# A change to a kernel

A Trainium2 kernel in raw Bass. Each change is traced through the code before it is run; then its result is given, and at the end why.

## The inputs

From the reference program:

~~~python
D_MODEL = 1024
BATCH = 1
SEQ = 256
DEPTH = 2
N_MIXERS = 2
N_RWKV_LAYERS = (DEPTH + 1) // 2
N_GMLP_LAYERS = DEPTH // 2
N_MEM = 256
RWKV_HEAD = 64
RWKV_HEADS = D_MODEL // RWKV_HEAD
LORA_DECAY = 64
LORA_AAA = 64
LORA_GATE = 160
GN_EPS = 64e-5
GMLP_CHUNK = 128
GMLP_WIDTH = 2 * D_MODEL
GMLP_GROUP_DIM = 128
GMLP_GROUPS = GMLP_WIDTH // GMLP_GROUP_DIM
XATTN_HEADS = 4
XATTN_HEAD_DIM = D_MODEL // XATTN_HEADS
D_FF = 2816
RMS_EPS = 1e-6
N_A_LAYERS = DEPTH // 2
N_B_LAYERS = DEPTH - N_A_LAYERS
A_HEADS = 8
A_KEY_DIM = 128
A_VAL_DIM = D_MODEL // A_HEADS
A_FORGET_DIM = A_HEADS * A_KEY_DIM
A_VAL_WIDTH = A_HEADS * A_VAL_DIM
A_IN_WIDTH = 2 * A_FORGET_DIM + 2 * A_VAL_WIDTH
A_CHUNK = 64
B_WINDOWS = (128, 512, 2048)
B_DILATIONS = (1, 4, 16)
B_GROUPS = 3
B_HEADS = 16
B_HEAD_DIM = D_MODEL // B_HEADS
B_QKV_WIDTH = B_GROUPS * B_HEADS * B_HEAD_DIM
B_BLOCK = 128
NUM_BUCKETS = 32
MAX_DISTANCE = 2048
EPS = 1e-6
_drawn_inputs = setup_inputs
def setup_inputs(seed=0):
    out = dict(first_inputs(seed))
    for name, value in second_inputs(seed + 1).items():
        if name != "x":
            out[name + "_2"] = value
    return out
def setup_inputs(seed=0):
    import zlib
    import numpy as np
    out = dict(_drawn_inputs(seed))
    spreads = {}
    factors = {'mem_norm': 4.624,
     'xattn_norm': 7.285,
     'rwkv_w1': 3.633,
     'rwkv_w2': 3.595,
     'rwkv_k_k': 2.846,
     'rwkv_ln_b': 6.795,
     'gmlp_v_norm': 5.664,
     'k_gain_2': 4.108,
     'b_q_gain_2': 3.857}
    for name, (base, spread) in spreads.items():
        noise = np.random.default_rng([zlib.crc32(name.encode()), seed]).standard_normal(out[name].shape)
        drawn = base * np.exp(spread * noise) if base else spread * noise
        out[name] = __import__('jax').numpy.asarray(drawn.astype(out[name].dtype))
    for name, factor in factors.items():
        out[name] = (out[name] * factor).astype(out[name].dtype)
    return out
~~~

## The kernel

This version passes the check below. Parts that the changes do not touch are left out, as marked.

~~~python
from contextlib import ExitStack
import math
import numpy as np
import concourse.bass as bass
from concourse import mybir
F32 = mybir.dt.float32
F32R = mybir.dt.float32r
I32 = mybir.dt.int32
ALU = mybir.AluOpType
ACT = mybir.ActivationFunctionType
AX = mybir.AxisListType
P = 128
T = 256
D = 1024
NC = D // P
# ... lines 16 to 19 left out
EPS = 1e-6
KB = 1024
class Steps:
    def __init__(self, sem, counts):
        self.sem, self.counts, self.n = sem, counts, 0
    def done(self, ins, label):
        ins.then_inc(self.sem, 1)
        self.n += 1
        self.counts[label] = self.n
    def wait(self, eng, label):
        eng.wait_ge(self.sem, self.counts.get(label, 1))
class Stage:
    def __init__(self, name, tiles, per_tile, width):
        self.name, self.tiles, self.per_tile, self.width = name, tiles, per_tile, width
# ... lines 34 to 37 left out
    at, out = 0, {}
# ... lines 39 to 52 left out
CHUNK = 64
HEAD = 64
# ... lines 55 to 61 left out
    same = r // CHUNK == c // CHUNK
    m = {"identity": r == c, "ones": r + c >= 0, "head_ones": same,
         "strict": same & (r < c), "incl": same & (r <= c), "causal": r <= c}
    for lv in range(6):
# ... lines 66 to 71 left out
def column_masks():
    low = (np.arange(P) < CHUNK).astype(np.float32)
    cols = [low, 1 - low, -low, low - 1, np.full(P, EPS), np.full(P, 64e-5), np.ones(P),
# ... lines 75 to 77 left out
LOW, HIGH, NEG_LOW, NEG_HIGH, C_EPS, C_GN_EPS, C_ONE, LOW_SCALED, HIGH_SCALED, ONE_HOT = range(10)
MASKS = ["identity", "ones", "head_ones", "strict", "incl", "causal"] + [f"pair{lv}" for lv in range(7)] + ["pair0_lower", "reset"]
# ... lines 80 to 116 left out
    seen, out = set(), []
# ... lines 118 to 126 left out
    for s, nxt in zip(out, out[1:] + [None]):
# ... lines 128 to 151 left out
def bcast(ap, n):
    return ap.unsqueeze(1).broadcast_to([P, n, ap.shape[-1]])
class Resources:
    def __init__(self, nc, ctx, io, counts):
# ... lines 156 to 169 left out
        self.cols = sb("cols", [P, ONE_HOT + 15])
        self.masks = sb("masks", [P, len(MASKS), P])
# ... lines 172 to 190 left out
        self.bank = [ctx.enter_context(nc.psum_tensor(f"bank{b}", [P, 512], F32)) for b in range(8)]
        self.ident, self.ones, self.head_ones = self.mask("identity"), self.mask("ones"), self.mask("head_ones")
# ... lines 193 to 210 left out
        self.mixer_loads = sem("mixer_loads")
# ... lines 212 to 214 left out
        self.pe_done = Steps(sem("mixer_products"), counts.setdefault("mixer_products", {}))
        self.act_done = Steps(sem("mixer_activations"), counts.setdefault("mixer_activations", {}))
        self.dve_done = Steps(sem("mixer_vectors"), counts.setdefault("mixer_vectors", {}))
        self.pool_done = Steps(sem("mixer_pool"), counts.setdefault("mixer_pool", {}))
        self.loads_before = 0
    def at(self, name, offset, shape, dt=F32):
        size = 4 * int(np.prod(shape[1:]))
        assert offset + size <= self.limit, (name, offset, size, self.limit)
        return self.nc.alloc_sbuf_tensor_at(name, shape, dt, offset=self.base + offset)
    def mask(self, name, n=1):
        i = MASKS.index(name)
        return self.masks[:, i, :] if n == 1 else self.masks[:, i:i + n, :]
    def v1(self, name, c):
        return self.vec[:, COL[name] + c:COL[name] + c + 1]
    def col(self, i):
        return self.cols[:, i:i + 1]
class Shared:
    def __init__(self, k, blocks):
        self.k, self.blocks = k, blocks
        self.stages, self.n_slabs, self.rows = plan(blocks)
# ... lines 235 to 238 left out
    def act_hi(self, act, s, q, width, turn):
# ... lines 240 to 245 left out
        act.activation(k.hi[:, q, :w], k.raw[:, q, :w], ACT.Copy).then_inc(k.hi_ready, 1)
# ... lines 247 to 275 left out
    def pe_slab(self, pe, s, bank, moving, ready=None, chunks=range(NC), first=True, whole=True, spare=3):
# ... lines 277 to 291 left out
    def keys_hi(self, act, c):
        k = self.k
        act.activation(k.Kh[:, c, :], k.X[:, c, :], ACT.Copy, scale=k.v1("kv_norm", c)).then_inc(k.kv_hi, 1)
# ... lines 295 to 383 left out
    def prep(self, eng, e, src, gain, c, split=True, square=True, wait=None):
        k = self.k
        ns, nq = self.split_n[e] + c, self.square_n[e] + c
        if e == "act":
            if wait:
                wait(c)
            if split:
                eng.activation(k.Hh[:, c, :], src[:, c, :], ACT.Copy, scale=k.v1(gain, c)).then_inc(k.h_hi, 1)
# ... lines 392 to 434 left out
    def dve_resid(self, dve, st, coef, gain, keys=False):
# ... lines 436 to 440 left out
        for c in range(NC):
            s = st.base + c * st.per_tile
            dve.wait_ge(k.slab_used, s + st.per_tile)
            dve.scalar_tensor_tensor(k.X[:, c, :], k.bank[s % RING][:, :T], coef, k.X[:, c, :],
                                     ALU.mult, ALU.add).then_inc(k.banks_freed, st.per_tile)
# ... lines 446 to 456 left out
    def norm(self, eng, e, then=None):
# ... lines 458 to 464 left out
        elif e == "act":
# ... lines 466 to 468 left out
            eng.activation(k.STD[:], k.bank[4][:, :T], ACT.Sqrt, bias=k.col(C_EPS), scale=1.0 / D).then_inc(k.std_ready, 1)
# ... lines 470 to 475 left out
class FeedForward:
    def __init__(self, sh, name, order, nxt, keys_next=False, keys_now=False):
# ... lines 478 to 483 left out
        done = 2 + FC * self.n
# ... lines 485 to 487 left out
    def act(self, act):
# ... lines 489 to 492 left out
        def body(i, ahead):
            for j in range(2):
# ... lines 495 to 503 left out
                act.activation(k.Ah[:, bass.ds(m, 1), :].rearrange("p a t -> p (a t)"), k.act32[:, j, :],
                               ACT.Copy).then_inc(k.ah_ready, 1)
# ... lines 506 to 542 left out
        self.VT = k.at("mem_vt", k.A0 + 8 * KB, [P, NC, T])
# ... lines 544 to 599 left out
        self.E = k.at(n + "E", a + 24 * KB, [P, 2, 2, T])
# ... lines 601 to 700 left out
class GatedMlp:
# ... lines 702 to 709 left out
        self.VT = k.at("gVT", a + 32 * KB, [P, 2 * self.G, P])
# ... lines 711 to 717 left out
        self.loads = 32 + k.loads_before
# ... lines 719 to 753 left out
    def act(self, act):
        sh, k, st = self.sh, self.k, self.uv
        act.dma_start(self.WS[:], k.io["ws"]).then_inc(k.mixer_loads, 16)
        act.dma_start(self.BS[:], k.io["bs"].partition_broadcast(P)).then_inc(k.mixer_loads, 16)
# ... lines 758 to 769 left out
        k.act_done.done(act.activation(k.STD[:], k.bank[4][:, :T], ACT.Sqrt, bias=k.col(C_EPS),
                                       scale=1.0 / (2 * D)), "g.std")
# ... lines 772 to 779 left out
    def dve(self, dve):
        sh, k, st = self.sh, self.k, self.uv
        sh.norm(dve, "dve")
        dve.wait_ge(k.mixer_loads, self.loads)
        causal = bcast(k.mask("causal"), self.G)
        k.dve_done.done(dve.tensor_tensor(self.WS[:], self.WS[:], causal, ALU.mult), "g.ws")
        sh.dve_project(dve, st, lambda i, q: self.TMP[:, q, :],
                       before=lambda i, q: dve.wait_ge(k.gelu_done, RING * i + q + 1))
# ... lines 788 to 793 left out
        for b in range(8):
            k.pe_done.wait(dve, f"g.sv{b}")
            ps = k.bank[4 + b % 4][:].rearrange("p (g c t) -> p g c t", g=2, c=2)
# ... lines 797 to 827 left out
class Hgrn2:
# ... lines 829 to 834 left out
        self.Q, self.CUM, self.K, self.V, self.G = (big(n, a + 8 * KB * j) for j, n in enumerate(("Q", "CUM", "K", "V", "G")))
        self.VT = k.at("hVT", a + 40 * KB, [P, 2, D])
        self.Y = big("Y", a + 48 * KB)
        self.LV = [big("LV0", a + 56 * KB), big("LV1", a + 64 * KB), big("LV2", 16 * KB)]
        self.S = k.at("hS", 24 * KB, [P, 2 * self.H, P])
# ... lines 840 to 843 left out
        self.LEVELS = [6, 5, 4, 3, 2, 1, 0]
    def pe(self, pe):
# ... lines 846 to 858 left out
        def gram(label, left, right, count):
            nonlocal n
            for b in range(count // 4):
                bank = 4 * (n % 2) + b
                if n >= 2:
                    k.dve_done.wait(pe, f"h.take{n - 2}.{b}")
                elif n == 1:
                    k.act_done.wait(pe, f"h.vt{b}")
                else:
                    pe.wait_ge(k.banks_freed, RING + sh.stage["hgrn_g"].base + NC)
                for j in range(4):
                    ins = pe.matmul(k.bank[bank][:, j * P:(j + 1) * P], left(4 * b + j), right(4 * b + j),
                                    start=True, stop=True)
                k.pe_done.done(ins, f"h.gram{n}.{b}")
            n += 1
        for lv in self.LEVELS:
# ... lines 875 to 915 left out
    def act(self, act):
# ... lines 917 to 956 left out
        for b in range(4):
            k.pe_done.wait(act, f"h.o{b}")
            sl = slice(2 * b, 2 * b + 2)
            ps = k.bank[4 + b][:].rearrange("p (h t) -> p h t", h=2)
# ... lines 961 to 969 left out
    def dve(self, dve):
        sh, k, H, C = self.sh, self.k, self.H, self.C
        def d(ins, label):
            k.dve_done.done(ins, label)
            k.dve_done.wait(dve, label)
# ... lines 975 to 990 left out
        def subtract(n, lv):
            b = 1 << lv
            a, cum = view(self.LV[n % 3], b), view(self.CUM, b)
            if n >= 3:
                k.pe_done.wait(dve, f"h.gram{n - 3}.3")
# ... lines 996 to 1004 left out
        def take(n, name):
            for b in range(4):
                k.pe_done.wait(dve, f"h.gram{n}.{b}")
                ps = k.bank[4 * (n % 2) + b][:].rearrange("p (u t) -> p u t", u=4)
# ... lines 1009 to 1037 left out
        for n, lv in enumerate(L):
# ... lines 1039 to 1045 left out
        k.pe_done.wait(dve, f"h.gram{n - 2}.3")
# ... lines 1047 to 1053 left out
        for b in range(2):
            k.pe_done.wait(dve, f"h.gram{n + 1}.{b}")
            ps = k.bank[4 * ((n + 1) % 2) + b][:].rearrange("p (u t) -> p u t", u=4)
# ... lines 1057 to 1077 left out
class Dilated:
# ... lines 1079 to 1085 left out
        self.K = [k.at(f"dK{z}", a + 3 * z * KB, [P, GROUPS, T]) for z in range(2)]
# ... lines 1087 to 1091 left out
        self.VT = k.at("dVT", a + 24 * KB, [P, 2, GROUPS, P])
        self.S = k.at("dS", a + 27 * KB, [P, 2, 9, P])
# ... lines 1094 to 1098 left out
        self.B = [k.at(f"dB{z}", (86 + 6 * z) * KB, [P, 2, GROUPS, T]) for z in range(2)]
# ... lines 1100 to 1106 left out
        self.loads = 32 + k.loads_before
# ... lines 1108 to 1121 left out
    def pe(self, pe):
# ... lines 1123 to 1125 left out
        for c in range(NC):
            for i, (x, g) in enumerate(self.ORDER):
# ... lines 1128 to 1134 left out
                if c == 0 and i == 0:
                    pe.wait_ge(k.mixer_loads, self.loads)
# ... lines 1137 to 1161 left out
        sh.pe_slab(pe, s, k.bank[0], moving, ready, chunks=range(last - 1), whole=False)
# ... lines 1163 to 1257 left out
    def act(self, act):
        sh, k = self.sh, self.k
        d = lambda ins, label: k.act_done.done(ins, label)
        act.dma_start(self.BT[:], k.io["bias_table"]).then_inc(k.mixer_loads, 16)
        act.dma_start(self.BL[:], k.io["bias_rows"]).then_inc(k.mixer_loads, 16)
# ... lines 1263 to 1309 left out
    def act_load(self, act, c):
        k = self.k
        if c >= 2:
            k.dve_done.wait(act, f"d.add{2 * (c - 2) + 1}")
        for e in range(2):
            src = bass.AP(self.bias.tensor, (2 * c + e) * REACH, [[1, P], [16 * REACH, GROUPS], [1, T]])
            act.dma_start(self.B[c % 2][:, e], src).then_inc(k.pair_loaded[c % 2], 16)
    def act_key_scales(self, act, c):
# ... lines 1318 to 1320 left out
        k.act_done.done(act.activation(self.RK[:, :2, :].rearrange("p g t -> p (g t)"), k.bank[7][:], ACT.Ln, bias=eps,
                                       scale=1.0 / HEAD), f"d.lk{c}")
# ... lines 1323 to 1331 left out
        k.act_done.done(act.activation(r, r, ACT.Exp, scale=-0.5), f"d.rq{c}")
# ... lines 1333 to 1410 left out
    def dve_bias(self, dve, u):
# ... lines 1412 to 1415 left out
        s, B, R = self.S[:, e], self.B[c % 2][:, e], self.RQ[:, c % 2]
# ... lines 1417 to 1423 left out
        k.dve_done.wait(dve, f"d.add{u}")
# ... lines 1425 to 1444 left out
class Rwkv7:
    DECAY = math.exp(-0.5)
    LEVELS = 5
    def __init__(self, sh, name, nxt):
# ... lines 1449 to 1458 left out
        self.R, self.K, self.V, self.SIG, self.A, self.G = (big(n, kb) for n, kb in
            (("R", 72), ("K", 80), ("V", 48), ("SIG", 88), ("A", 96), ("G", 56)))
# ... lines 1461 to 1465 left out
        self.W2 = k.at("rW2", 32 * KB, [P, D])
        self.A2 = k.at("rA2", 36 * KB, [P, D])
        self.G2 = k.at("rG2", 40 * KB, [P, 2, D])
        self.KN, self.TA, self.SQ = big("KN", 104), big("TA", 0), big("SQ", 8)
        self.CS, self.PP, self.BV, self.PI = big("CS", 16), big("PP", 24), big("BV", 64), big("PI", 72)
        self.TOH = k.at("rTOH", 112 * KB, [16, NC, P])
        self.S16 = k.at("rS16", 116 * KB, [16, T])
        self.AR = k.at("rAR", 0, [P, NC, 2, 2, P])
        self.BK = k.at("rBK", 16 * KB, [P, NC, 2, 2, T])
# ... lines 1475 to 1486 stand in the diff
        self.TOH2 = k.at("rTOH2", 88 * KB, [16, NC, P])
        self.S16b = k.at("rS16b", 92 * KB, [16, T])
        self.Oh, self.Ol = big("Oh", 96, F32R), big("Ol", 104, F32R)
        self.loads = [k.loads_before + 16 * n for n in (8, 9, 10)]
        k.loads_before += 16 * 10
    def pe(self, pe):
# ... lines 1493 to 1499 left out
        pe.wait_ge(k.mixer_loads, self.loads[0])
        pe.wait_ge(k.rstd_ready, sh.norm_n["pe"])
        for x, w, bank, cols, src in (("w", self.W1, 5, slice(0, 64), self.XW), ("a", self.A1, 6, slice(0, 64), self.XA),
                                      ("g", self.G1, 7, slice(0, 128), self.XG), ("h", self.G1, 4, slice(128, 160), self.XG)):
# ... lines 1504 to 1509 left out
        for n in range(12):
            kind, pair = "wag"[n // 4], n % 4
            k.act_done.wait(pe, "r.t" + kind)
# ... lines 1513 to 1534 left out
        pe.wait_ge(k.mixer_loads, self.loads[1])
# ... lines 1536 to 1539 left out
                ins = pe.matmul(k.bank[4 + b][:, j * T:(j + 1) * T], self.TOH[:, 2 * b + j, :], self.S16[:], start=True, stop=True)
            k.pe_done.done(ins, f"r.rb{b}")
        for b in range(4):
            for j in range(2):
                ins = pe.matmul(k.bank[b][:, j * T:(j + 1) * T], k.head_ones, self.BV[:, 2 * b + j, :], start=True, stop=True)
            k.pe_done.done(ins, f"r.bs{b}")
# ... lines 1546 to 1558 stand in the diff
        for j in (1, 2):
            for c in range(NC):
                k.dve_done.wait(pe, f"r.u{c}" if j == 1 else f"r.z1{c}")
                if j == 1:
                    k.pool_done.wait(pe, f"r.gti{c}")
                    k.act_done.wait(pe, "r.y7")
                    k.dve_done.wait(pe, "r.ht7")
                k.pe_done.done(pe.matmul(k.bank[c][:, :P], self.gti(c, j), self.z(c, j - 1), start=True, stop=True), f"r.z{j}{c}")
        for c in range(NC):
            k.dve_done.wait(pe, f"r.z2{c}")
            k.dve_done.wait(pe, f"r.ht{c}")
            for j in (1, 2, 3):
                ins = pe.matmul(k.bank[c][:, T + (j - 1) * 64:T + j * 64], self.z(c, j - 1),
                                self.AR[:, c, j // 2, 1, (j % 2) * 64:(j % 2 + 1) * 64], start=True, stop=True)
# ... lines 1573 to 1585 left out
        pe.wait_ge(k.mixer_loads, self.loads[2])
# ... lines 1587 to 1598 left out
    def gti(self, c, j):
        return self.BK[:, c, 0, 0, (j - 1) * P:j * P]
    def z(self, c, j):
        return self.BK[:, c, 1, j // 2, (j % 2) * P:(j % 2 + 1) * P]
    def pe_before(self, pe, c):
        k, z, AR, BK = self.k, c % 2, self.AR, self.BK
        def freed(steps, label, first_steps, first_label):
            if c >= 2:
                steps.wait(pe, f"{label}{c - 2}")
# ... lines 1608 to 1654 stand in the diff
    def pe_invert(self, pe, c):
        k, z = self.k, c % 2
        D, DT, LN = self.D[z], self.DT[z], self.LN[z]
# ... lines 1658 to 1688 stand in the diff
        k, z = self.k, c % 2
        AX, VT, BKT, LN, MQ = self.AX[z], self.VT[z], self.BKT[z], self.LN[z], self.MQ[z]
# ... lines 1691 to 1721 stand in the diff
                hf, n = half_of[j]
                ins = pe.matmul(k.bank[4][:, (j - 1) * P:j * P], AX[:, 0, 2 * hf:2 * hf + 2, :].rearrange("p e f -> p (e f)"), BKT[:, n, 0, :], start=True, stop=True)
            k.pe_done.done(ins, f"r.gt{c}")
        def u_():
            if nxt:
                k.act_done.wait(pe, f"r.t1{c + 1}")
            else:
                k.dve_done.wait(pe, f"r.u{c - 1}")
            for j in range(3):
                hf, n = half_of[j]
                out = k.bank[5][:, j * P:(j + 1) * P]
                pe.matmul(out, BKT[:, n, 0, :], AX[:, 1, 2 * hf:2 * hf + 2, :], start=True, stop=False)
                ins = pe.matmul(out, BKT[:, n, 1, :], VT[:, hf, :], start=False, stop=True)
            k.pe_done.done(ins, f"r.u{c}")
        def ht():
            if nxt:
                k.act_done.wait(pe, f"r.t2{c + 1}")
            else:
                k.dve_done.wait(pe, f"r.ht{c - 1}")
            for hf in range(2):
                for e in range(2):
                    ins = pe.matmul(k.bank[6][e * 64:(e + 1) * 64, hf * P:(hf + 1) * P], AX[:, 0, 2 * hf + e, :],
                                    LN[:, hf, e, 1, :], start=True, stop=True, skip_group_check=True)
# ... lines 1745 to 1751 stand in the diff
                for e in range(2):
                    out = k.bank[7][e * 64:(e + 1) * 64, hf * P:(hf + 1) * P]
                    pe.matmul(out, AX[:, 1, 2 * hf + e, :], LN[:, hf, e, 1, :], start=True, stop=False, skip_group_check=True)
                    ins = pe.matmul(out, VT[:, hf, e * 64:(e + 1) * 64], MQ[:, hf, e, 1, :], start=False, stop=True,
                                    skip_group_check=True)
            k.pe_done.done(ins, f"r.y{c}")
        return {"x1": x1, "w": w, "gt": gt, "u": u_, "ht": ht, "y": y}
    def act(self, act):
        sh, k, st = self.sh, self.k, self.st
        d = lambda ins, label: k.act_done.done(ins, label)
        load = lambda dst, src: act.dma_start(dst, k.io[src]).then_inc(k.mixer_loads, 16)
# ... lines 1763 to 1765 left out
        load(self.LOWER[:], "lower")
# ... lines 1767 to 1788 left out
        for n in range(12):
            kind, pair = "wag"[n // 4], n % 4
# ... lines 1791 to 1811 left out
        d(act.activation(self.PP[:], self.CS[:], ACT.Exp, scale=-self.DECAY), "r.p")
        k.act_done.wait(act, "r.p")
        d(act.activation(self.PT[:], self.PP[:, :, CHUNK - 1::CHUNK], ACT.Copy), "r.pt")
        k.pool_done.wait(act, "r.dd")
        d(act.activation(self.SIG[:], self.SIG[:], ACT.Exp, scale=-self.DECAY), "r.pprev")
        k.dve_done.wait(act, "r.R")
        d(act.activation(self.PI[:], self.CS[:], ACT.Exp, scale=self.DECAY), "r.pinv")
# ... lines 1819 to 1829 stand in the diff
            if c + 1 < NC:
                self.act_before(act, c + 1)
        k.pe_done.wait(act, "r.ys7")
        if sh.memory:
            act.dma_start(sh.memory.M[:], k.io["mem"]).then_inc(k.mem_loaded, 16)
# ... lines 1835 to 1839 left out
        d(act.activation(self.S16b[:], k.bank[4][:16, :T], ACT.Sqrt, bias=k.cols[:16, C_GN_EPS:C_GN_EPS + 1], scale=1.0 / HEAD), "r.ystd")
        if sh.memory:
            sh.memory.act_start(act)
        for b in range(4):
            k.dve_done.wait(act, f"r.yn{b}")
            for c in (2 * b, 2 * b + 1):
                d(act.activation(self.YC[:, c, :], self.YC[:, c, :], ACT.Identity, bias=k.v1("ln_b", c), scale=k.v1("ln_w", c)), f"r.yl{b}")
            if b:
                k.pool_done.wait(act, f"r.yg{b - 1}")
                d(act.activation(self.Oh[:, 2 * b - 2:2 * b, :], self.YC[:, 2 * b - 2:2 * b, :], ACT.Copy), f"r.oh{b - 1}")
        k.pool_done.wait(act, "r.yg3")
        d(act.activation(self.Oh[:, 6:8, :], self.YC[:, 6:8, :], ACT.Copy), "r.oh3")
        if sh.memory:
            sh.memory.act_finish(act)
        sh.act_resid(act, st["o"], self.next_gain)
# ... lines 1855 to 1863 stand in the diff
        k.pe_done.wait(act, f"r.t2{c}")
# ... lines 1865 to 1873 stand in the diff
        k.pe_done.wait(act, f"r.x1{c}")
        d(act.activation(self.AX[z][:, 1], k.bank[2][:, :T].rearrange("p (u f) -> p u f", u=4), ACT.Copy), f"r.x1{c}")
        k.pe_done.wait(act, f"r.w{c}")
        d(act.activation(self.AX[z][:].rearrange("p k u f -> p u k f"), k.bank[3][:].rearrange("p (u k f) -> p u k f", u=4, k=2), ACT.Copy), f"r.w{c}")
        k.pe_done.wait(act, f"r.y{c}")
        d(act.activation(self.AR[:, c, :, 0, :], k.bank[7][:, :T].rearrange("p (h t) -> p h t", h=2), ACT.Copy), f"r.y{c}")
    def dve(self, dve):
        sh, k, st = self.sh, self.k, self.st
        def d(ins, label):
            k.dve_done.done(ins, label)
        def dw(ins, label):
            k.dve_done.done(ins, label)
            k.dve_done.wait(dve, label)
        sh.norm(dve, "dve")
        dve.wait_ge(k.rstd_ready, sh.norm_n["dve"])
        def mixed(x, j, dst):
            for c in range(NC):
                d(dve.scalar_tensor_tensor(dst[:, c, :], self.DX[:, c, :], k.v1(f"mu{j}", c), self.H[:, c, :], ALU.mult, ALU.add),
# ... lines 1892 to 1933 left out
        def sums():
            for c in range(NC):
                for half in range(2):
                    sl = slice(half * P, (half + 1) * P)
                    d(dve.tensor_tensor_scan(self.CS[:, c, sl], k.mask("reset"), self.SIG[:, c, sl], 0.0, ALU.mult, ALU.add), "r.cs")
            for c in range(NC):
                d(dve.scalar_tensor_tensor(self.BV[:, c, :], self.R[:, c, :], k.v1("r_k", c), self.K[:, c, :], ALU.mult, ALU.mult), "r.bp")
# ... lines 1941 to 1946 left out
        d(dve.tensor_tensor(self.AR[:, :, :, 1, :], halves(self.R[:]), halves(self.PP[:]), ALU.mult), "r.R")
        for b in range(4):
            k.pe_done.wait(dve, f"r.rb{b}")
            sl = slice(2 * b, 2 * b + 2)
            ps = k.bank[4 + b][:].rearrange("p (c t) -> p c t", c=2)
            d(dve.tensor_tensor(self.KN[:, sl, :], self.KN[:, sl, :], ps, ALU.mult), "r.kn")
        k.dve_done.wait(dve, "r.kn")
        dw(dve.tensor_tensor(self.A[:], self.KN[:], self.A[:], ALU.mult), "r.b")
# ... lines 1955 to 1972 stand in the diff
        for j in (1, 2):
            for c in range(NC):
                k.pe_done.wait(dve, f"r.z{j}{c}")
                zj = self.z(c, j)
                d(dve.scalar_tensor_tensor(zj, k.bank[c][:, :P], self.PT[:, c, j:j + 1], zj, ALU.mult, ALU.add), f"r.z{j}{c}")
        for c in range(NC):
            k.pe_done.wait(dve, f"r.ys{c}")
            y1, y2 = self.AR[:, c, 0, 0, 64:], self.AR[:, c, 1, 0, :]
            d(dve.tensor_tensor(y1, y1, k.bank[c][:, T:T + 64], ALU.add), f"r.y{c}")
            d(dve.tensor_tensor(y2, y2, k.bank[c][:, T + 64:T + 192], ALU.add), f"r.y{c}")
        for b in range(4):
            k.pe_done.wait(dve, f"r.mean{b}")
            sl = slice(2 * b, 2 * b + 2)
            ps = k.bank[4 + b][:].rearrange("p (c h t) -> p c h t", c=2, h=2)
            d(dve.scalar_tensor_tensor(halves(self.YC[:, sl, :]), ps, -1.0 / HEAD, self.AR[:, sl, :, 0, :], ALU.mult, ALU.add), f"r.yc{b}")
        k.act_done.wait(dve, "r.ystd")
        d(dve.reciprocal(self.S16b[:], self.S16b[:]), "r.yr")
        for b in range(4):
# ... lines 1991 to 1994 left out
            ps = k.bank[4 + b][:].rearrange("p (c t) -> p c t", c=2)
            d(dve.tensor_tensor(self.YC[:, sl, :], self.YC[:, sl, :], ps, ALU.mult), f"r.yn{b}")
# ... lines 1997 to 1999 left out
        for b in range(4):
            k.act_done.wait(dve, f"r.oh{b}")
            sl = slice(2 * b, 2 * b + 2)
# ... lines 2003 to 2006 left out
    def dve_bonus(self, dve, b):
        k, sl = self.k, slice(2 * b, 2 * b + 2)
        k.act_done.wait(dve, f"r.yl{b}")
        k.dve_done.done(dve.tensor_tensor(self.YC[:, sl, :], self.YC[:, sl, :], self.BV[:, sl, :], ALU.add), f"r.yv{b}")
    def dve_before(self, dve, c):
# ... lines 2012 to 2020 stand in the diff
        def side(t, b, s):
            return t[:].rearrange("p u (n b) -> p u n b", b=2 * b)[:, :, :, s * b:(s + 1) * b]
        for lv in range(1, self.LEVELS + 1):
# ... lines 2024 to 2037 stand in the diff
        return steps
    def dve_after(self, dve, c):
        k = self.k
        def gt():
            k.pe_done.wait(dve, f"r.gt{c}")
            dst = self.BK[:, c, 0, 0, :].rearrange("p (j t) -> p j t", j=2)
            k.dve_done.done(dve.tensor_tensor(dst, k.bank[4][:, :T].rearrange("p (j t) -> p j t", j=2),
                                              bcast(k.head_ones, 2), ALU.mult), f"r.gt{c}")
# ... lines 2046 to 2050 left out
        def ht():
            k.pe_done.wait(dve, f"r.ht{c}")
            r = self.AR[:, c, :, 1, :]
            k.dve_done.done(dve.tensor_tensor(r, r, k.bank[6][:, :T].rearrange("p (h t) -> p h t", h=2), ALU.add), f"r.ht{c}")
        return {"gt": gt, "u": u, "ht": ht}
    def pool(self, pool):
        sh, k, st = self.sh, self.k, self.st
        d = lambda ins, label: k.pool_done.done(ins, label)
        k.dve_done.wait(pool, "r.cs")
        d(pool.tensor_tensor(self.SIG[:], self.CS[:], self.SIG[:], ALU.subtract), "r.dd")
# ... lines 2061 to 2088 stand in the diff
            d(pool.tensor_tensor(self.YC[:, sl, :], self.YC[:, sl, :], self.G[:, sl, :], ALU.mult), f"r.yg{b}")
    def pool_after(self, pool, c):
        k = self.k
        k.dve_done.wait(pool, f"r.gt{c}")
        g = self.BK[:, c, 0, 0, :].rearrange("p (j t) -> p j t", j=2)
        k.pool_done.done(pool.tensor_tensor(g, g, bcast(k.ident, 2), ALU.add), f"r.gti{c}")
def make_blocks(sh, blocks):
    out, n_ffn = [], 0
    flow = [b for b in blocks if b != "mem"]
    for n, b in enumerate(flow):
        nxt = flow[n + 1] if n + 1 < len(flow) else None
        gain = "final_norm" if nxt == "final" else GAIN_OF.get(nxt)
# ... lines 2101 to 2192 left out
def slabs(w, group, tiles=None):
# ... lines 2194 to 2277 left out
~~~

## The check

Each version is built for the chip and then run in the instruction-level simulator with its race detector on. The run must end, and the outputs must be finite and agree with the reference within bounds. A version can fail by a data race, a semaphore race, a deadlock, NaN or inf, wrong values, a read of memory that it has not written, or a refusal by the build. The simulator fills memory that was never written with NaN and refuses most reads of bytes that still belong to an earlier tile. The race detector takes semaphore waits and drains, with what follows from them, as order. Queue order serves between TensorE's matmuls and transposes, except in the row-tile case below; on another engine it does not order a compute instruction's write after an earlier compute instruction's read, whatever the distance. It also counts as data races, when nothing orders them, two engines on one PSUM bank and 32-partition quadrant, reads included; two matmuls from different row tiles of one tiling mode into one bank and quadrant; and two Pool instructions in which different Q7 cores both read or both write the same 16 partitions, the cores being counted from each operand's start partition. A wait on an engine's compute instruction covers its earlier compute instructions. Most reads of SBUF or PSUM bytes last written under another tensor's name are refused, padding included.

## Change 1, to the kernel above

~~~diff
--- before.py
+++ after.py
@@ -1475,12 +1475,14 @@
         s = 72
         self.LN = [k.at(f"rLN{z}", (s + 18 * z) * KB, [P, 2, 2, 2, P]) for z in range(2)]
         self.MQ = [k.at(f"rMQ{z}", (s + 18 * z + 4) * KB, [P, 2, 2, 2, P]) for z in range(2)]
-        self.D = [k.at(f"rD{z}", (s + 18 * z + 8) * KB, [P, 4, P]) for z in range(2)]
-        self.DT = [k.at(f"rDT{z}", (s + 18 * z + 10) * KB, [P, 4, P]) for z in range(2)]
+        self.D = [k.at(f"rD{z}", (s + 18 * z + 8) * KB, [P, 4, CHUNK]) for z in range(2)]
+        self.DT = [k.at(f"rDT{z}", (s + 18 * z + 10) * KB, [P, 4, CHUNK]) for z in range(2)]
         self.AX = [k.at(f"rAX{z}", (s + 18 * z + 12) * KB, [P, 2, 4, HEAD]) for z in range(2)]
         self.VT = [k.at(f"rVT{z}", (s + 18 * z + 14) * KB, [P, 2, P]) for z in range(2)]
         self.BKT = [k.at(f"rBKT{z}", (s + 18 * z + 15) * KB, [P, 3, 2, P]) for z in range(2)]
-        self.E = [k.at(f"rE{lv}", (108 + 2 * lv) * KB, [P, 4, P]) for lv in range(self.LEVELS)]
+        self.E = [k.at(f"rE{lv}", (108 + lv) * KB, [P, 4, CHUNK]) for lv in range(self.LEVELS)]
+        self.LOWC = k.at("rLOWC", 113 * KB, [P, self.LEVELS, CHUNK // 2])
+        self.DIAG = k.at("rDIAG", 114 * KB, [P, 3, CHUNK])
         self.LOWER = k.at("rLOWER", 118 * KB, [P, self.LEVELS, 64])
         self.PT = k.at("rPT", 119 * KB + 256, [P, NC, 4])
         self.YC, self.YSQ = big("YC", 72), big("YSQ", 80)
@@ -1546,13 +1548,9 @@
         for c in range(-1, NC + 1):
             after = self.pe_after(pe, c - 1) if c >= 1 else {}
             before = self.pe_before(pe, c + 1) if c + 1 < NC else {}
-            if c == -1:
-                for step in ("l", "g1", "t", "g2"):
-                    before[step]()
-                continue
-            inv = self.pe_invert(pe, c) if c < NC else {}
-            for step in ("e1", "x1", "c1", "w", "e2", "gt", "u", "c2", "ht", "e3", "y", "c3", "l", "e4", "g1", "c4",
-                         "t", "e5", "g2", "c5"):
+            inv = self.pe_invert(pe, c) if 0 <= c < NC else {}
+            for step in ("e1", "x1", "c1", "w", "e2", "gt", "u", "c2", "ht", "y", "e3", "g1", "c3", "l", "e4", "t1", "c4",
+                         "g2", "e5", "t2", "c5"):
                 for part in (inv, after, before):
                     if step in part:
                         part[step]()
@@ -1608,47 +1606,49 @@
             elif c == 1:
                 first_steps.wait(pe, f"{first_label}0")
         def l():
-            if c == 0:
-                k.act_done.wait(pe, "r.bk1")
-                k.dve_done.wait(pe, "r.bk1")
-            freed(k.act_done, "r.x1", k.act_done, "r.g2b")
-            for u in range(4):
-                hf, e = u // 2, u % 2
-                ins = pe.matmul(k.bank[2][:, u * P:(u + 1) * P], AR[:, c, hf, 0, :], BK[:, c, 0, e, hf * P:(hf + 1) * P],
-                                start=True, stop=True)
+            freed(k.act_done, "r.x1", k.dve_done, "r.g2b")
+            freed(k.act_done, "r.y", k.dve_done, "r.g2a")
+            for hf in range(2):
+                for i, e in ((0, 0), (1, 1), (1, 0), (0, 1)):
+                    f, at = self.rows(e), hf * P + i * CHUNK
+                    ins = pe.matmul(k.bank[(2, 7)[e]][self.rows(i), hf * CHUNK:(hf + 1) * CHUNK], AR[f, c, hf, 0, i * CHUNK:(i + 1) * CHUNK],
+                                    BK[f, c, 0, 0, at:at + CHUNK], start=True, stop=True, skip_group_check=True)
             k.pe_done.done(ins, f"r.l{c}")
-        def gram(kind, hf, bank, label):
-            for e in range(2):
-                ins = pe.matmul(k.bank[bank][:, e * T:(e + 1) * T], BK[:, c, kind, e, hf * P:(hf + 1) * P],
-                                AR[:, c, hf, :, :].rearrange("p k t -> p (k t)"), start=True, stop=True)
+        def gram(kind, banks, label):
+            for hf in range(2):
+                for e in range(2):
+                    f = self.rows(e)
+                    ins = pe.matmul(k.bank[banks[e]][:, hf * T:(hf + 1) * T], BK[f, c, kind, 0, hf * P:(hf + 1) * P],
+                                    AR[f, c, hf, :, :].rearrange("p k t -> p (k t)"), start=True, stop=True)
             k.pe_done.done(ins, label)
         def g1():
-            freed(k.act_done, "r.w", k.act_done, "r.g1a")
-            gram(0, 0, 3, f"r.g1a{c}")
-            freed(k.dve_done, "r.gt", k.act_done, "r.g1b")
-            gram(0, 1, 4, f"r.g1b{c}")
-        def t():
+            if c == 0:
+                k.act_done.wait(pe, "r.bs3")
+                k.dve_done.wait(pe, "r.K")
+            freed(k.act_done, "r.w", k.dve_done, "r.g1a")
+            freed(k.dve_done, "r.gt", k.dve_done, "r.g1b")
+            gram(0, (3, 4), f"r.g1{c}")
+        def t1():
             freed(k.dve_done, "r.u", k.act_done, "r.t1")
             for hf in range(2):
                 pe.transpose(k.bank[5][:, hf * P:(hf + 1) * P], AR[:, c, hf, 0, :], k.ident)
                 ins = pe.transpose(k.bank[5][:, (2 + hf) * P:(3 + hf) * P], self.V[:, c, hf * P:(hf + 1) * P], k.ident)
             k.pe_done.done(ins, f"r.t1{c}")
+        def t2():
             freed(k.dve_done, "r.ht", k.act_done, "r.t2")
             for kind in range(2):
                 for hf in range(2):
-                    for e in range(2):
-                        o = (2 * kind + hf) * P + e * HEAD
-                        ins = pe.matmul(k.bank[6][:, o:o + HEAD], BK[:, c, kind, e, hf * P:(hf + 1) * P],
-                                        k.ident[:, e * HEAD:(e + 1) * HEAD], start=True, stop=True)
+                    o = (2 * kind + hf) * P
+                    ins = pe.transpose(k.bank[6][:, o:o + P], BK[:, c, kind, 0, hf * P:(hf + 1) * P], k.ident)
             k.pe_done.done(ins, f"r.t2{c}")
         def g2():
-            freed(k.act_done, "r.y", k.act_done, "r.g2a")
-            gram(1, 0, 7, f"r.g2a{c}")
             k.dve_done.wait(pe, f"r.l{c}")
-            gram(1, 1, 2, f"r.g2b{c}")
-        return {"l": l, "g1": g1, "t": t, "g2": g2}
-    def cols(self, t, u, b, side):
-        return t[:, u, :].rearrange("p (n b) -> p n b", b=2 * b)[:, :, side * b:(side + 1) * b]
+            gram(1, (7, 2), f"r.g2{c}")
+        return {"l": l, "g1": g1, "t1": t1, "t2": t2, "g2": g2}
+    def rows(self, i):
+        return slice(i * CHUNK, (i + 1) * CHUNK)
+    def cols(self, t, i, u, b, side):
+        return t[self.rows(i), u, :].rearrange("p (n b) -> p n b", b=2 * b)[:, :, side * b:(side + 1) * b]
     def level_banks(self, c, lv):
         n = (self.LEVELS * c + lv) % 2
         return n, 1 - n
@@ -1658,31 +1658,33 @@
         steps = {}
         for lv in range(1, self.LEVELS + 1):
             a, b = self.level_banks(c, lv)
+            def tiles(out, left, right):
+                for u in range(4):
+                    for i in range(2):
+                        ins = pe.matmul(out[self.rows(i), u * 32:(u + 1) * 32], left(u, i), right(u, i),
+                                        start=True, stop=True, skip_group_check=True)
+                return ins
             def e(lv=lv, a=a):
                 if lv == 1:
-                    k.pool_done.wait(pe, f"r.dt{c}")
+                    k.pool_done.wait(pe, f"r.d{c}")
                     if c:
-                        k.dve_done.wait(pe, f"r.cd5{c - 1}")
+                        k.dve_done.wait(pe, f"r.ct4{c - 1}")
                 else:
                     k.dve_done.wait(pe, f"r.cd{lv - 1}{c}")
-                for u in range(4):
-                    ins = pe.matmul(k.bank[a][:, u * 64:(u + 1) * 64], LN[:, u // 2, u % 2, 0, :],
-                                    self.cols(D, u, 1 << lv, 0), start=True, stop=True)
-                k.pe_done.done(ins, f"r.e{lv}{c}")
+                k.pe_done.done(tiles(k.bank[a], lambda u, i: LN[self.rows(i), u // 2, u % 2, 0, self.rows(i)],
+                                     lambda u, i: self.cols(D, i, u, 1 << lv, 0)), f"r.e{lv}{c}")
             def cc(lv=lv, a=a, b=b):
+                E = self.E[lv - 1]
                 k.dve_done.wait(pe, f"r.e{lv}{c}")
                 if lv > 1:
                     k.dve_done.wait(pe, f"r.ct{lv - 1}{c}")
                 elif c:
                     k.dve_done.wait(pe, f"r.ct5{c - 1}")
-                E = self.E[lv - 1]
-                for u in range(4):
-                    ins = pe.matmul(k.bank[b][:, u * 64:(u + 1) * 64], DT[:, u, :], self.cols(E, u, 1 << lv, 0), start=True, stop=True)
-                k.pe_done.done(ins, f"r.c{lv}{c}")
-                for u in range(4):
-                    ins = pe.matmul(k.bank[a][:, u * 64:(u + 1) * 64], E[:, u, :], self.cols(DT, u, 1 << lv, 1),
-                                    start=True, stop=True)
-                k.pe_done.done(ins, f"r.k{lv}{c}")
+                if lv < self.LEVELS:
+                    k.pe_done.done(tiles(k.bank[b], lambda u, i: DT[self.rows(i), u, :],
+                                         lambda u, i: self.cols(E, i, u, 1 << lv, 0)), f"r.c{lv}{c}")
+                k.pe_done.done(tiles(k.bank[a], lambda u, i: E[self.rows(i), u, :],
+                                     lambda u, i: self.cols(DT, i, u, 1 << lv, 1)), f"r.k{lv}{c}")
             steps[f"e{lv}"], steps[f"c{lv}"] = e, cc
         return steps
     def pe_after(self, pe, c):
@@ -1691,31 +1693,32 @@
         nxt = c + 1 < NC
         half_of = {0: (0, 0), 1: (0, 2), 2: (1, 1)}
         def x1():
-            if nxt:
-                k.act_done.wait(pe, f"r.g2b{c + 1}")
-            else:
+            k.dve_done.wait(pe, f"r.g2b{c + 1 if nxt else c}")
+            if not nxt:
                 k.act_done.wait(pe, f"r.x1{c - 1}")
-            k.pool_done.wait(pe, f"r.mq{c}")
             k.act_done.wait(pe, f"r.t1{c}")
             for u in range(4):
                 hf, e = u // 2, u % 2
-                ins = pe.matmul(k.bank[2][:, u * 64:(u + 1) * 64], MQ[:, hf, e, 0, :], VT[:, hf, e * 64:(e + 1) * 64],
-                                start=True, stop=True)
+                for i in range(2):
+                    r = self.rows(i)
+                    ins = pe.matmul(k.bank[2][r, u * 64:(u + 1) * 64], MQ[r, hf, e, 0, r], VT[r, hf, e * 64:(e + 1) * 64],
+                                    start=True, stop=True, skip_group_check=True)
             k.pe_done.done(ins, f"r.x1{c}")
         def w():
-            k.act_done.wait(pe, f"r.g1a{c + 1}" if nxt else f"r.w{c - 1}")
+            if nxt:
+                k.dve_done.wait(pe, f"r.g1a{c + 1}")
+            else:
+                k.act_done.wait(pe, f"r.w{c - 1}")
             k.act_done.wait(pe, f"r.x1{c}")
             k.dve_done.wait(pe, f"r.ct5{c}")
             for u in range(4):
-                hf, e = u // 2, u % 2
-                ins = pe.matmul(k.bank[3][:, u * P:(u + 1) * P], self.DT[z][:, u, :],
-                                AX[:, :, u, :], start=True, stop=True)
+                for i in range(2):
+                    r = self.rows(i)
+                    ins = pe.matmul(k.bank[3][r, u * P:(u + 1) * P], self.DT[z][r, u, :], AX[r, :, u, :],
+                                    start=True, stop=True, skip_group_check=True)
             k.pe_done.done(ins, f"r.w{c}")
         def gt():
-            if nxt:
-                k.act_done.wait(pe, f"r.g1b{c + 1}")
-            else:
-                k.dve_done.wait(pe, f"r.gt{c - 1}")
+            k.dve_done.wait(pe, f"r.g1b{c + 1}" if nxt else f"r.gt{c - 1}")
             k.act_done.wait(pe, f"r.w{c}")
             k.act_done.wait(pe, f"r.t2{c}")
             for j in (1, 2):
@@ -1745,7 +1748,7 @@
             k.pe_done.done(ins, f"r.ht{c}")
         def y():
             if nxt:
-                k.act_done.wait(pe, f"r.g2a{c + 1}")
+                k.dve_done.wait(pe, f"r.g2a{c + 1}")
             else:
                 k.act_done.wait(pe, f"r.y{c - 1}")
             for hf in range(2):
@@ -1819,11 +1822,6 @@
         for b in range(4):
             k.pe_done.wait(act, f"r.bs{b}")
             d(act.activation(self.BV[:, 2 * b:2 * b + 2, :], k.bank[b][:].rearrange("p (c t) -> p c t", c=2), ACT.Copy), f"r.bs{b}")
-        k.dve_done.wait(act, "r.B")
-        for e, m in enumerate((LOW, HIGH)):
-            d(act.activation(self.BK[:, :, 0, e, :], self.A[:], ACT.Copy, scale=k.col(m)), "r.bk0")
-        k.dve_done.wait(act, "r.K")
-        d(act.activation(self.BK[:, :, 1, 0, :], self.K[:], ACT.Copy, scale=k.col(LOW)), "r.bk1")
         for c in range(-1, NC + 1):
             if c >= 1:
                 self.act_after(act, c - 1)
@@ -1855,9 +1853,6 @@
     def act_before(self, act, c):
         k, z = self.k, c % 2
         d = lambda ins, label: k.act_done.done(ins, label)
-        for hf in range(2):
-            k.pe_done.wait(act, f"r.g1{'ab'[hf]}{c}")
-            d(act.activation(self.LN[z][:, hf].rearrange("p e k t -> p (e k t)"), k.bank[3 + hf][:], ACT.Copy), f"r.g1{'ab'[hf]}{c}")
         k.pe_done.wait(act, f"r.t1{c}")
         d(act.activation(self.AX[z][:, 0], k.bank[5][:, :T].rearrange("p (u f) -> p u f", u=4), ACT.Copy), f"r.t1{c}")
         d(act.activation(self.VT[z][:], k.bank[5][:, T:].rearrange("p (h f) -> p h f", h=2), ACT.Copy), f"r.t1{c}")
@@ -1865,9 +1860,6 @@
         src = k.bank[6][:].rearrange("p (k h f) -> p h k f", k=2, h=2)
         d(act.activation(self.BKT[z][:, 0:2, :, :], src, ACT.Copy, scale=k.col(LOW)), f"r.t2{c}")
         d(act.activation(self.BKT[z][:, 2, :, :], src[:, 0, :, :], ACT.Copy, scale=k.col(HIGH)), f"r.t2{c}")
-        for hf, bank in ((0, 7), (1, 2)):
-            k.pe_done.wait(act, f"r.g2{'ab'[hf]}{c}")
-            d(act.activation(self.MQ[z][:, hf].rearrange("p e k t -> p (e k t)"), k.bank[bank][:], ACT.Copy), f"r.g2{'ab'[hf]}{c}")
     def act_after(self, act, c):
         k, z = self.k, c % 2
         d = lambda ins, label: k.act_done.done(ins, label)
@@ -1955,18 +1947,15 @@
         k.act_done.wait(dve, "r.pprev")
         d(dve.scalar_tensor_tensor(self.AR[:, :, :, 0, :], halves(self.KN[:]), -1.0, halves(self.SIG[:]), ALU.mult, ALU.mult), "r.A")
         k.act_done.wait(dve, "r.pinv")
-        d(dve.tensor_tensor(self.A[:], self.A[:], self.PI[:], ALU.mult), "r.B")
-        d(dve.tensor_tensor(self.K[:], self.K[:], self.PI[:], ALU.mult), "r.K")
-        k.dve_done.wait(dve, "r.K")
-        d(dve.tensor_scalar(self.BK[:, :, 1, 1, :], self.K[:], k.col(HIGH), None, ALU.mult), "r.bk1")
-        k.act_done.wait(dve, "r.bk1")
-        k.pool_done.wait(dve, "r.bv")
-        dve.wait_ge(k.mixer_loads, self.loads[0])
+        d(dve.tensor_tensor(self.BK[:, :, 0, 0, :], self.A[:], self.PI[:], ALU.mult), "r.B")
+        d(dve.tensor_tensor(self.BK[:, :, 1, 0, :], self.K[:], self.PI[:], ALU.mult), "r.K")
+        k.pool_done.wait(dve, "r.diag")
         for c in range(-1, NC + 1):
             after = self.dve_after(dve, c - 1) if c >= 1 else {}
             before = self.dve_before(dve, c + 1) if c + 1 < NC else {}
             inv = self.dve_invert(dve, c) if 0 <= c < NC else {}
-            for step in ("e1", "c1", "e2", "gt", "u", "c2", "ht", "e3", "c3", "l", "e4", "c4", "e5", "c5"):
+            for step in ("e1", "c1", "e2", "gt", "u", "c2", "ht", "e3", "g1a", "c3", "g1b", "l", "e4", "c4", "g2a", "e5",
+                         "g2b", "c5"):
                 for part in (inv, after, before):
                     if step in part:
                         part[step]()
@@ -2012,9 +2001,19 @@
         k, z = self.k, c % 2
         def l():
             k.pe_done.wait(dve, f"r.l{c}")
-            k.dve_done.done(dve.tensor_tensor(self.D[z][:], k.bank[2][:].rearrange("p (u t) -> p u t", u=4),
-                                              bcast(k.mask("pair0_lower"), 4), ALU.mult), f"r.l{c}")
-        return {"l": l}
+            for e, bank in ((0, 2), (1, 7)):
+                out = self.D[z][:].rearrange("p (h e) t -> p h e t", h=2)[:, :, e, :]
+                k.dve_done.done(dve.tensor_tensor(out, k.bank[bank][:, :P].rearrange("p (h t) -> p h t", h=2),
+                                                  bcast(self.DIAG[:, 1, :], 2), ALU.mult), f"r.l{c}")
+        def gram(kind, e, bank):
+            def step():
+                k.pe_done.wait(dve, f"r.g{kind}{c}")
+                out = (self.LN, self.MQ)[kind - 1][z][:, :, e, :, :].rearrange("p h k t -> p h (k t)")
+                m = k.mask("strict", 2).rearrange("p k t -> p (k t)")
+                k.dve_done.done(dve.tensor_tensor(out, k.bank[bank][:].rearrange("p (h x) -> p h x", h=2), bcast(m, 2), ALU.mult),
+                                f"r.g{kind}{'ab'[e]}{c}")
+            return step
+        return {"l": l, "g1a": gram(1, 0, 3), "g1b": gram(1, 1, 4), "g2a": gram(2, 0, 7), "g2b": gram(2, 1, 2)}
     def dve_invert(self, dve, c):
         k, z = self.k, c % 2
         steps = {}
@@ -2024,14 +2023,16 @@
             b = 1 << lv
             def e(lv=lv, b=b):
                 k.pe_done.wait(dve, f"r.e{lv}{c}")
-                ps = k.bank[self.level_banks(c, lv)[0]][:, :T].rearrange("p (u n b) -> p u n b", u=4, b=b)
-                m = self.LOWER[:, lv - 1, :].rearrange("p (n b) -> p n b", b=b).unsqueeze(1).broadcast_to([P, 4, 64 // b, b])
+                ps = k.bank[self.level_banks(c, lv)[0]][:, :P].rearrange("p (u n b) -> p u n b", u=4, b=b)
+                m = self.LOWC[:, lv - 1, :].rearrange("p (n b) -> p n b", b=b).unsqueeze(1).broadcast_to([P, 4, 32 // b, b])
                 k.dve_done.done(dve.tensor_tensor(side(self.E[lv - 1], b, 0), ps, m, ALU.mult), f"r.e{lv}{c}")
             def cc(lv=lv, b=b):
                 a, other = self.level_banks(c, lv)
                 for t, s, bank, made, label in ((self.D[z], 0, other, "r.c", "r.cd"), (self.DT[z], 1, a, "r.k", "r.ct")):
+                    if lv == self.LEVELS and s == 0:
+                        continue
                     k.pe_done.wait(dve, f"{made}{lv}{c}")
-                    ps = k.bank[bank][:, :T].rearrange("p (u n b) -> p u n b", u=4, b=b)
+                    ps = k.bank[bank][:, :P].rearrange("p (u n b) -> p u n b", u=4, b=b)
                     v = side(t, b, s)
                     k.dve_done.done(dve.tensor_tensor(v, v, ps, ALU.add), f"{label}{lv}{c}")
             steps[f"e{lv}"], steps[f"c{lv}"] = e, cc
@@ -2061,28 +2062,34 @@
         k.dve_done.wait(pool, "r.K")
         for lv in range(self.LEVELS):
             d(pool.memset(self.E[lv][:], 0.0), "r.zero")
+        pool.wait_ge(k.mixer_loads, self.loads[0])
+        k.pool_done.wait(pool, "r.zero")
+        for i in range(2):
+            r = self.rows(i)
+            d(pool.tensor_copy(self.LOWC[r], self.LOWER[r, :, i * 32:(i + 1) * 32]), "r.diag")
+            for j, name in enumerate(("pair0", "pair0_lower", "identity")):
+                d(pool.tensor_copy(self.DIAG[r, j, :], k.masks[r, MASKS.index(name), r]), "r.diag")
+        k.pool_done.wait(pool, "r.diag")
         k.act_done.wait(pool, "r.bs3")
         d(pool.tensor_tensor(self.BV[:], self.BV[:], self.V[:], ALU.mult), "r.bv")
-        ident4 = bcast(k.ident, 4)
+        k.pool_done.wait(pool, "r.bv")
+        ident4 = bcast(self.DIAG[:, 2, :], 4)
         for c in range(-1, NC + 1):
+            if c >= 1:
+                self.pool_after(pool, c - 1)
             if c + 1 < NC:
                 n, z = c + 1, (c + 1) % 2
+                k.dve_done.wait(pool, f"r.g1b{n}")
+                k.pool_done.wait(pool, f"r.gti{c - 1}" if c >= 1 else "r.d0" if c == 0 else "r.bv")
+                for i in range(2):
+                    r = self.rows(i)
+                    m = self.DIAG[r, 0, :].unsqueeze(1).unsqueeze(1).broadcast_to([CHUNK, 2, 2, CHUNK])
+                    out = self.DT[z][r].rearrange("p (h e) t -> p h e t", h=2)
+                    d(pool.tensor_tensor(out, self.LN[z][r, :, :, 0, r], m, ALU.mult), f"r.dm{n}")
+                k.pool_done.wait(pool, f"r.dm{n}")
+                d(pool.tensor_tensor(self.DT[z][:], self.DT[z][:], ident4, ALU.add), f"r.dt{n}")
                 k.dve_done.wait(pool, f"r.l{n}")
                 d(pool.tensor_tensor(self.D[z][:], self.D[z][:], ident4, ALU.add), f"r.d{n}")
-                m = k.mask("strict", 2).unsqueeze(1).broadcast_to([P, 2, 2, P])
-                for hf in range(2):
-                    k.act_done.wait(pool, f"r.g1{'ab'[hf]}{n}")
-                    d(pool.tensor_tensor(self.LN[z][:, hf], self.LN[z][:, hf], m, ALU.mult), f"r.ln{n}")
-                    k.pool_done.wait(pool, f"r.ln{n}")
-                    d(pool.tensor_tensor(self.DT[z][:, 2 * hf:2 * hf + 2, :], self.LN[z][:, hf, :, 0, :],
-                                         bcast(k.mask("pair0"), 2), ALU.mult), f"r.dm{n}")
-                k.pool_done.wait(pool, f"r.dm{n}")
-                d(pool.tensor_tensor(self.DT[z][:], self.DT[z][:], ident4, ALU.add), f"r.dt{n}")
-                for hf in range(2):
-                    k.act_done.wait(pool, f"r.g2{'ab'[hf]}{n}")
-                    d(pool.tensor_tensor(self.MQ[z][:, hf], self.MQ[z][:, hf], m, ALU.mult), f"r.mq{n}")
-            if c >= 1:
-                self.pool_after(pool, c - 1)
         for b in range(4):
             k.dve_done.wait(pool, f"r.yv{b}")
             sl = slice(2 * b, 2 * b + 2)
~~~

### Trace

1. The hunks, in the diff's order.
 - Buffers: `D`, `DT` and `E` shrink to `[P, 4, CHUNK]`. `E` moves to `(108 + lv) * KB`. `LOWC` (113 KB, 640 bytes) and `DIAG` (114 KB, 768 bytes) are new.
 - PE loop: `y` moves before `e3`, `g1` goes ahead of `l`, and `t` splits into `t1` and `t2`.
 - `pe_before`: `l` writes banks 2 and 7; grams use 64-row operands into (3,4) and (7,2); `t2` becomes plain transposes.
 - `pe_invert`: 64x64 tiles, with the level-5 product into `b` dropped.
 - `pe_after`: `x1` and `w` use 64-row tiles, and gram waits name DVE.
 - ACT loses the `r.bk` copies and gram copies.
 - DVE writes `BK` directly and evacuates the grams with masks.
 - Pool builds `LOWC` and `DIAG`, then `dm`, `dt` and `d` in a new order.

2. Does the space overlay live bytes? `E` covers 108–113 KB, over `KN` (104–112) and `TOH` (112–116); `LOWC` and `DIAG` also lie over `TOH`. Pool waits `r.K` first. `KN` was last read at `r.A`, ahead of `r.K`. `TOH` was read by the `r.rb` products, which DVE waited for at `r.kn`. `LOWER` starts at 118 KB. No live byte is taken.

3. `BK` spans 16–48 KB over `CS`, `PP`, `W2`, `A2` and `G2`, and DVE now writes it at `r.B`. DVE itself read `PP` at `r.R`, and DVE queue order would not cover that write. ACT waits `r.R` before `r.pinv`, and DVE waits `r.pinv`, so the chain closes. `CS` is read by Pool at `r.dd` (waited by ACT before `r.pprev`) and by ACT up to `r.pinv`. The loop `for n in range(12)` on ACT precedes `r.p`; its body is left out.

4. Is an unwritten `BK` slot read? Only slots `[kind, 0]` are filled now. `l`, `g1`, `g2`, `t2`, `gt` and `gti` use slot 0. `z(c, 2)` lies in `[1, 1, 0:128]`. The `u` step of `dve_after`, whose body is left out, makes `r.u`; PE's `u_` fills three 128-column products in bank 5, matching z0 to z2. Nothing printed reads the empty slots before that.

5. First trip, c = -1. PE `g1` for 0 waits `r.bs3` and `r.K`: banks 0–3 have been read by ACT, and banks 4–7 by DVE at `r.kn`. Then `l` takes banks 2 and 7, and `g2` waits `r.l0`, whose count covers both DVE reads. DVE runs g1a, g1b, l, g2a, g2b, matching PE order. `LN[0]` at 72 KB overlays `PI`, read by DVE at `r.K`; g1a waits PE `r.g10`, which follows the `r.K` wait. Ordered.

6. Row tiles: can two row tiles meet in one bank and quadrant? In `l`, row tile e writes only bank `(2, 7)[e]`. In `gram`, tile e writes only `banks[e]`. In `tiles`, `x1` and `w`, row tile i writes partitions `rows(i)`, hence quadrants 0–1 or 2–3. The check counts collisions between row tiles only for one tiling mode in one bank and quadrant. Between `l` (e=1 in bank 7) and `g2` (e=0 there) stands `r.l`; between `g2` and `x1` in bank 2 stands `r.g2b`. These separations hold.

7. Middle trip, c = 3: after is 2, before is 4. `x1` waits `r.g2b3`, `w` waits `r.g1a3` and `r.ct52`, `gt` waits `r.g1b3`, and `y` waits `r.g2a3`, all issued on the previous trip. `g1` for 4 needs ACT `r.w2` and DVE `r.gt2`; both producers were issued earlier. `l` for 4 needs ACT `r.x12` and `r.y2`; `y` precedes it on PE. DVE `g1a` waits `r.g14`, issued after e3 and before c3, in DVE's order too. ACT does `after` 2, then t1 and t2 for 4. No cycle appears.

8. Buffer reuse with z = 0: DVE writes `LN[0]` for 4 after `r.g14`, which follows `ht` and `y` for 2 on PE. That is where `y` standing ahead of `g1` matters. `MQ[0]` follows `r.g24`, likewise later. Pool writes `DT[0]` after `r.g1b4`, hence after `w` for 2. Pool's earlier read of `LN[0]` precedes `r.d2`, which PE waited at e1. `D[0]` is rewritten after `r.l4`, long past e5 for 2.

9. Level banks: does dropping cd5 lose an order? `e1` for c uses bank (5c+1)%2. The last reader there is level 4 of c-1, through `r.ct4`, and that is the new wait. `c1` uses the other bank and waits `r.ct5`. For lv > 1, `e` waits cd of the level before and `c` waits its ct. At level 5, `k5` writes bank a after `r.e5`, with `DT` settled by `r.ct4`. `D` after level 5 has no reader. Closed.

10. Pool cores: `dm` on rows 64–127 counts its cores from 64, unlike a full instruction. The GPSIMD page says consecutive Pool instructions are no barrier. `r.zero` precedes the copies, `r.diag` precedes `bv`, and `r.bv`, `r.d0` or `r.gti{c-1}` precedes `dm`, with `r.dm` before `dt`. The two halves touch disjoint partitions. For c ≥ 1 the `gti` wait also covers the earlier `d`.

11. Values: `LOWER[r, :, i*32:(i+1)*32]` picks chunk i's compact columns; b = 32 still fits (n = 1). `DIAG` takes the diagonal 64-blocks. `l` stores u = 2h+e through `"p (h e) t"`. Grams land as `[h, (k t)]`, matching strict and incl, adjacent in `MASKS`. `t2` transposes the unmasked half and ACT still masks by LOW and HIGH. `x1` and `w` use diagonal blocks, all that is nonzero. Sizes agree: 4 × 32 = 128 columns in `[:, :P]`.

12. Removed waits: DVE dropped `mixer_loads`, but Pool waits it before `r.diag`, which DVE waits; `LOWER` is now read by Pool only. The dropped `r.bv` reaches DVE later through PE's `r.gti` waits and `r.z1`. ACT's dropped `r.K` returns through PE `r.t10`.

13. Last trips: at c = 8, `x1` waits `r.g2b7` and `r.x16`, `w` waits `r.w6`, `gt` waits `r.gt6`, and Pool runs only `pool_after` 7. The later z products wait `r.y7` and `r.ht7`, so every bank has been read.

14. No fault follows from the printed lines. The riskiest new access is DVE's rewrite of `LN[z]`, closed by `k.pe_done.wait(dve, f"r.g{kind}{c}")` with `y` ahead of `g1`. Left-out lines (`u`'s body, the ACT gate loop) are the residual doubt. The forecast is a pass.

Verdict before the run: it passes the check (chance of passing: 82 in 100).

### Result

The version passed the check. It also gave the right result on a Trainium2 chip.

## Why change 1 passed

A near version failed with a data race:

~~~text
RaceCondition: Serialization hazard (Pool instruction with Q7 core 4 writing SBUF partitions 64-79 then Pool instruction with Q7 core 0 writing SBUF partitions 64-79): the earlier instruction is Pool instruction #11 and engine Pool is only synchronized with Pool instructions through #6 when the current instruction issues; two Q7 cores both reading, or both writing, the same 16 SBUF partitions at the same time can corrupt data and hang the Pool engine (seen on trn2 hardware). Make the Pool engine wait for the earlier instruction's completion before it issues the current one.
Earlier instruction:
[cut]
~~~

From that version to this one:

~~~diff
--- before.py
+++ after.py
@@ -1950,5 +1950,5 @@
         d(dve.tensor_tensor(self.BK[:, :, 0, 0, :], self.A[:], self.PI[:], ALU.mult), "r.B")
         d(dve.tensor_tensor(self.BK[:, :, 1, 0, :], self.K[:], self.PI[:], ALU.mult), "r.K")
-        k.pool_done.wait(dve, "r.zero")
+        k.pool_done.wait(dve, "r.diag")
         for c in range(-1, NC + 1):
             after = self.dve_after(dve, c - 1) if c >= 1 else {}
@@ -2064,12 +2064,14 @@
             d(pool.memset(self.E[lv][:], 0.0), "r.zero")
         pool.wait_ge(k.mixer_loads, self.loads[0])
+        k.pool_done.wait(pool, "r.zero")
         for i in range(2):
             r = self.rows(i)
-            d(pool.tensor_copy(self.LOWC[r], self.LOWER[r, :, i * 32:(i + 1) * 32]), "r.zero")
+            d(pool.tensor_copy(self.LOWC[r], self.LOWER[r, :, i * 32:(i + 1) * 32]), "r.diag")
             for j, name in enumerate(("pair0", "pair0_lower", "identity")):
-                d(pool.tensor_copy(self.DIAG[r, j, :], k.masks[r, MASKS.index(name), r]), "r.zero")
+                d(pool.tensor_copy(self.DIAG[r, j, :], k.masks[r, MASKS.index(name), r]), "r.diag")
+        k.pool_done.wait(pool, "r.diag")
         k.act_done.wait(pool, "r.bs3")
         d(pool.tensor_tensor(self.BV[:], self.BV[:], self.V[:], ALU.mult), "r.bv")
-        k.pool_done.wait(pool, "r.zero")
+        k.pool_done.wait(pool, "r.bv")
         ident4 = bcast(self.DIAG[:, 2, :], 4)
         for c in range(-1, NC + 1):
@@ -2079,4 +2081,5 @@
                 n, z = c + 1, (c + 1) % 2
                 k.dve_done.wait(pool, f"r.g1b{n}")
+                k.pool_done.wait(pool, f"r.gti{c - 1}" if c >= 1 else "r.d0" if c == 0 else "r.bv")
                 for i in range(2):
                     r = self.rows(i)
~~~

The change most easily breaks on Pool, where instructions over all 128 partitions now alternate with ones starting at partition 64. The message and check give the deciding rule: two Q7 cores must not both write the same 16 partitions unordered. The GPSIMD page adds that consecutive Pool instructions are no barrier.

In a full instruction core 4 writes partitions 64–79. In `self.LOWC[r]` with i = 1, core 0 does, although the bytes differ. Between the `memset` of `E` and these copies the near version waited only on `k.mixer_loads`, not on any Pool instruction. The message names no code lines, but #11 after synchronization through #6 fits the five memsets being #7 to #11, so the pair is likely the last memset and the upper `LOWC` copy.

`k.pool_done.wait(pool, "r.zero")` now separates them. The same hunk's `"r.diag"` wait separates the upper copies from the full `r.bv` instruction, and its `"r.bv"` wait covers the way into the loop. In the loop, the wait on `r.bv`, `r.d0` or `r.gti{c - 1}` stands before the half-height `r.dm`, and `r.dm` is waited before the full `r.dt`. What these later waits prevent was not run separately. This version passed both the simulator and the chip.

The trace in hindsight. Step 10 decided it: it saw that `dm` "counts its cores from 64" and listed the waits `r.zero`, `r.diag`, `r.bv`, `r.d0` and `r.gti{c-1}`. Step 14 named the `LN[z]` rewrite as riskiest, while the near version broke at the place step 10 closed. Step 3 leaned on the left-out ACT loop body, step 4 on the left-out `u` body, and step 11 on `LOWER`'s column layout, whose construction is not printed. The pass with correct values settles those doubts for this input, and the chip run agrees.

To carry over. When a change adds Pool instructions starting at partition 64 beside full-height ones, check a completion wait at every switch between them, both ways, even where their bytes differ.
